# A change to a kernel

A Trainium2 kernel in raw Bass. Each change is traced through the code before it is run; then its result is given, and at the end why.

## The inputs

From the reference program:

~~~python
D_MODEL = 1024
BATCH = 1
SEQ = 256
DEPTH = 2
PLE_DIM = 256
ROPE_THETA = 500000.0
NORM_EPS = 1e-6
Q_BLOCK = 128
DA_HEADS = 4
DA_DQK = 64
DA_DV = 2 * DA_DQK
DA_ROT = DA_DQK // 4
SSD_HEADS = 8
SSD_HEADDIM = 64
SSD_DINNER = SSD_HEADS * SSD_HEADDIM
SSD_GROUPS = 2
SSD_DSTATE = 128
SSD_CONV = 4
SSD_CHUNK = 128
SSD_CONV_DIM = SSD_DINNER + 2 * SSD_GROUPS * SSD_DSTATE
GLA_HEADS = 4
GLA_DK = 64
GLA_DV = 128
GLA_GATE_RANK = 16
GLA_GATE_NORMALIZER = 16.0
GLA_CHUNK = 64
DA_WIDTH = DA_HEADS * DA_DV
GLA_WIDTH = GLA_HEADS * GLA_DV
MIX_WIDTH = DA_WIDTH + SSD_DINNER + GLA_WIDTH
D_FF = -(-8 * D_MODEL // (3 * 256)) * 256
IN_SIZES = (
    DA_HEADS * 2 * DA_DQK,
    DA_HEADS * 2 * DA_DQK,
    DA_WIDTH,
    SSD_DINNER,
    SSD_CONV_DIM,
    SSD_HEADS,
    GLA_HEADS * GLA_DK,
    GLA_HEADS * GLA_DK,
    GLA_WIDTH,
    GLA_WIDTH,
    GLA_GATE_RANK,
)
IN_COLS = sum(IN_SIZES)
IN_SPLITS = tuple(int(v) for v in np.cumsum(IN_SIZES)[:-1])
DEPTH_2 = 1
def setup_inputs(seed=0):
    out = dict(first_inputs(seed))
    for name, value in second_inputs(seed + 1).items():
        if name != "x":
            out[name + "_2"] = value
    return out
def setup_inputs(seed=0):
    import zlib
    import numpy as np
    out = dict(_drawn_inputs(seed))
    spreads = {}
    factors = {'da_q_norm': 3.383,
     'da_k_norm': 4.221,
     'da_lambda_q1': 2.843,
     'da_sub_norm': 3.709,
     'ssd_norm': 2.718,
     'gla_b_gate': 5.251,
     'gla_norm': 3.696,
     'norm1_g_2': 3.499,
     'hg_lower_bounds_2': 3.283,
     'hg_norm_g_2': 5.91,
     'conv_b_2': 3.985,
     'lru_b_r_2': 8.0,
     'lru_b_i_2': 7.051,
     'norm2_g_2': 3.295,
     'b_group_2': 4.441,
     'b_router_2': 5.323,
     'final_g_2': 2.818}
    for name, (base, spread) in spreads.items():
        noise = np.random.default_rng([zlib.crc32(name.encode()), seed]).standard_normal(out[name].shape)
        drawn = base * np.exp(spread * noise) if base else spread * noise
        out[name] = __import__('jax').numpy.asarray(drawn.astype(out[name].dtype))
    for name, factor in factors.items():
        out[name] = (out[name] * factor).astype(out[name].dtype)
    return out
~~~

## The kernel

This version passes the check below. Parts that the changes do not touch are left out, as marked.

~~~python
import math
from contextlib import ExitStack
import concourse.bass as bass
from concourse import mybir
import numpy as np
F32 = mybir.dt.float32
I32 = mybir.dt.int32
ACT = mybir.ActivationFunctionType
ALU = mybir.AluOpType
AX = mybir.AxisListType
P = 128
D = 1024
KD = D // P
SEQ = 256
NT = SEQ // P
DEPTH = 2
EPS = 1e-6
SLOT = 4096
NB = 3
NPS = 8
# ... lines 21 to 29 left out
NM = 16
# ... lines 31 to 33 left out
NG, EPG = 4, 8
NE = NG * EPG
DE = 512
KE = DE // P
SL = 64
PAIRS = NE // 2
NXS = 8
# ... lines 41 to 51 left out
def unit_tiles(first, last):
    return [(("unit", u), 1) for u in range(first, last + 1)]
SECOND_TILES = (
    [("m1", 4), ("hf", 4), ("hq", 2)]
    + [tile for i in range(4) for tile in ((("lx", i), 2), (("lev", i), 2))]
# ... lines 57 to 63 stand in the diff
    for name, count in [("cp", 2)]:
        first[name] = n
# ... lines 66 to 74 left out
        first[name] = n
        n += count
    return first, n
TILE, N_TILES = number_tiles()
ROWS1 = 58
CP1 = dict(an=0, fn=8, cw=16, cb=48, gb=56)
CP2 = dict(n1=0, lb=8, cw=16, cb=48, br=56, bi=64, lam=72)
# ... lines 82 to 89 stand in the diff
    w = d["w_in"][layer].rearrange("(k p) n -> p k n", p=P)
    T = lambda name: TILE[name, layer]
# ... lines 92 to 143 left out
def program(nc, d, out):
    LOADS = first_loads(d, 0) + first_loads(d, 1) + second_loads(d)
# ... lines 146 to 152 left out
    N_LOADS = len(LOADS)
# ... lines 154 to 157 left out
    with ExitStack() as ctx:
        def sb(name, shape, dt=F32):
            return ctx.enter_context(nc.sbuf_tensor(name, shape, dt))
        sems = {}
        def sem(name):
            if name not in sems:
                sems[name] = ctx.enter_context(nc.semaphore(name))
            return sems[name]
        ring = sb("weights", [P, NB, SLOT])
        h = sb("h", [P, NT, D])
        hmeta = sb("h_meta", [P, D])
# ... lines 169 to 175 stand in the diff
        cp2 = sb("cp2", [P, 80])
        gw2 = sb("gw2", [GLA_RANK, DEPTH, 256])
        wrt = sb("wrt", [P, KD, NG + NE])
        ident = sb("ident", [P, P])
        tri = sb("tri", [P, P])
        tri64 = sb("tri64", [P, P])
        ones = sb("ones", [P, P])
# ... lines 183 to 193 left out
        passes = sb("passes", [P, 1], I32)
        place_i = sb("place_i", [P, SL], I32)
# ... lines 196 to 198 left out
        st2 = sb("st2", [P, 64])
        mhalf = sb("mhalf", [P, 64])
        s8 = sb("s8", [P, 32, 32])
        arena = sb("arena", [P, 22400])
        psum = [ctx.enter_context(nc.psum_tensor(f"bank{i}", [P, 512], F32)) for i in range(NPS)]
# ... lines 204 to 206 left out
            def take(self, *shape):
                n = int(np.prod(shape))
                v = arena[:, self.at:self.at + n]
                self.at += n
                assert self.at <= 22400, self.at
                if len(shape) == 2:
                    v = v.rearrange("p (a b) -> p a b", a=shape[0])
                elif len(shape) == 3:
                    v = v.rearrange("p (a b c) -> p a b c", a=shape[0], b=shape[1])
                elif len(shape) == 4:
                    v = v.rearrange("p (a b c e) -> p a b c e", a=shape[0], b=shape[1], c=shape[2])
                return v
# ... lines 219 to 241 left out
        mflat = mix[:, :, :].rearrange("p a b -> p (a b)")
# ... lines 243 to 268 left out
        S = c.take(2, HG_H, P)
# ... lines 270 to 285 left out
        mTt = mflat[:, 1024:3072].rearrange("p (a b) -> p a b", a=KD)
# ... lines 287 to 289 left out
        c = Carve(4 * SLOT)
        yE = c.take(D)
# ... lines 292 to 298 stand in the diff
        hidT = mflat[:, 1152:1664].rearrange("p (k n) -> p k n", k=KE)
        xsE = mflat[:, 1664:2688].rearrange("p (k n) -> p k n", k=KD)
# ... lines 301 to 306 stand in the diff
        def bc1v(layer, name):
            o, n = BC1[name]
            return bc[:, layer * NBC1 + o:layer * NBC1 + o + n]
        def bc2v(name):
            o, n = BC2[name]
            return bc[:, o:o + n]
        def slot(ch, k, n, off=0):
# ... lines 314 to 317 left out
            def next(self, name, by=1):
                self.seen[name] = self.seen.get(name, 0) + by
                return self.seen[name]
        def psum_full(tile):
            return sem(f"psum_full{tile % NPS}")
        def psum_free(tile):
            return sem(f"psum_free{tile % NPS}")
        def fills(tile):
            return tile // NPS + 1
# ... lines 327 to 339 left out
        def _(sp):
            sp.dma_start(h[:, :, :], d["x"][0].rearrange("(t p) n -> p t n", p=P)).then_inc(sem("x_loaded"), 16)
            for ch, (parts, _) in enumerate(LOADS):
                if ch >= NB:
                    kind, at = freed[ch - NB]
# ... lines 345 to 348 left out
                for off, k, nn, src, *part in parts:
                    dst = slot(ch, k, nn, off)
                    if part:
                        dst = dst[:, :, part[0][0]:part[0][1]]
# ... lines 353 to 370 left out
            def ring_free(q):
                kind, at = freed[N_LOADS - NB + q]
# ... lines 373 to 391 left out
            for k in range(KE):
                for e in range(2):
                    i = 6 * PAIRS - 2 + e
                    sp.dma_start(expert_slot[i % NXS][:, D * k:D * k + D], wsrc[4 + e][NE - 2 + e][:, D * k:D * k + D]).then_inc(sem(f"last_down{k}"), 16)
            sp.wait_ge(sem("passes_ready"), 1)
            n_passes = sp.value_load(passes[0:1, 0:1], min_val=1, max_val=MAX_PASSES)
            with sp.If(n_passes > 1):
                with sp.Fori(1, n_passes) as turn:
                    with sp.Fori(0, PAIRS) as i:
                        n = turn * PAIRS + i
                        for c6 in range(6):
                            if c6 % 2 == 0:
# ... lines 404 to 410 stand in the diff
        def _(g):
            n = Counts()
            g.memset(ident[:, :], 0.0).then_inc(sem("g_zero"), 1)
            g.memset(ones[:, :], 1.0).then_inc(sem("g_zero"), 1)
# ... lines 415 to 437 left out
                g.tensor_tensor(st2[:, at:at + cols], st1[:, at:at + cols], mhalf[:, 0:cols], ALU.pow).then_inc(sem("power_done"), 1)
# ... lines 439 to 442 left out
            for layer in range(DEPTH):
# ... lines 444 to 456 left out
                if layer == DEPTH - 1:
                    rsqrt(1, 2)
# ... lines 459 to 465 stand in the diff
                if layer == 0:
                    layer_rows(g, 1, "bc1_loaded")
                    g.dma_start(hmeta[0:NM, :], d["meta_tokens_2"]).then_inc(sem("route_weights_loaded"), 16)
                    g.dma_start(wrt[:, :, 0:NG], d["w_group_2"][0].rearrange("(p k) n -> p k n", p=P),
                                allow_slow_non_contiguous=True).then_inc(sem("route_weights_loaded"), 16)
                    for q in range(NG):
                        g.dma_start(wrt[:, :, NG + EPG * q:NG + EPG * q + EPG], d["w_router_2"][0, q].rearrange("(p k) n -> p k n", p=P),
                                    allow_slow_non_contiguous=True).then_inc(sem("route_weights_loaded"), 16)
# ... lines 474 to 480 left out
        def _(pe):
            n = Counts()
            mm = nc.tensor.matmul
            def claim(tile):
                if tile >= NPS:
                    pe.wait_ge(psum_free(tile - NPS), fills(tile - NPS))
                return psum[tile % NPS]
# ... lines 488 to 505 left out
            def transposes(tile, src, cols, q=P):
                b = claim(tile)
                for j, at in enumerate(cols):
                    ins = nc.tensor.transpose(b[:, q * j:q * j + q], src[0:q, at:at + P], ident[0:q, 0:q])
                ins.then_inc(psum_full(tile), 1)
            def turn(tile, src, t, ready):
                pe.wait_ge(sem(ready), n.next(ready))
                for half in range(2):
                    transposes(tile + 2 * t + half, src[:, t, :], [512 * half + P * j for j in range(4)])
# ... lines 515 to 517 left out
            def rows_out(tile, ch, k_chunks, lhs, apart, first_rows=None, lhs_tile=None, ahead={}):
                banks = [claim(tile + i) for i in range(4)]
                last = k_chunks - 1
                order = [(k, (0, 1)) for k in range(k_chunks - apart)]
                order += [(k, (t,)) for t in range(NT) for k in range(k_chunks - apart, k_chunks)]
                for k, turns in order:
                    c_ = ch + k // 4
                    if k % 4 == 0 and 0 in turns:
                        pe.wait_ge(chunk_full(c_), full_at[c_])
                    if lhs_tile is not None and 0 in turns and k >= k_chunks - NPS:
                        pe.wait_ge(psum_free(lhs_tile + k), fills(lhs_tile + k))
                    if k in ahead and 0 in turns:
                        ahead[k]()
                    if first_rows is not None and turns == (1,) and k == last:
                        first_rows()
                    w = slot(c_, min(4, k_chunks - (k - k % 4)), D)
                    for t in turns:
                        for half in range(2):
                            i = 2 * t + half
                            ins = mm(banks[i][:, :], lhs(k, t), w[:, k % 4, 512 * half:512 * half + 512], start=(k == 0), stop=(k == last))
                            if k == last:
                                ins.then_inc(psum_full(tile + i), 1)
                    if k % 4 == 3 and k != last and 1 in turns:
                        ins.then_inc(sem("chunks_used"), 1)
                return ch + (k_chunks + 3) // 4
# ... lines 543 to 909 left out
            for m in range(KD):
# ... lines 911 to 914 left out
                if m % 2:
                    ins.then_inc(psum_full(TILE["ub"] + m // 2), 1)
# ... lines 917 to 942 stand in the diff
                pe.wait_ge(sem("pick_ready"), n + 1)
                if before is not None:
                    pe.wait_ge(sem("y_ready"), before)
                for q in range(2):
                    for c4 in range(4):
                        for t in range(NT):
                            ins = mm(psum[2 + q][:, P * c4:P * c4 + P], xn[:, t, 512 * q + P * c4:512 * q + P * c4 + P], pick[:, t, :],
                                     start=(t == 0), stop=(t == NT - 1))
                    ins.then_inc(sem("xs_full"), 1)
            def landed(n, c6):
                if isinstance(n, int):
                    at, times = (6 * n + c6) % NXS, (6 * n + c6) // NXS + 1
                    if n < PAIRS - 1 or c6 < 4:
                        pe.wait_ge(sem(f"expert_chunk{at}"), 16 * times)
                else:
                    at = c6
                    before = 6 * PAIRS // NXS
                    pe.wait_ge(sem(f"expert_chunk{at}"), n * 16 + 16 * (1 + before - PAIRS))
                return expert_slot[at]
# ... lines 962 to 967 stand in the diff
                return ins
            def sum_up(n, first, turns=range(NT)):
                pe.wait_ge(sem("y_ready"), n * 2 + 2)
                pe.wait_ge(sem("pickT_ready"), n + 1)
                for t in turns:
                    for half in range(2):
                        ins = mm(psum[4 + 2 * t + half][:, :], pickT[:, P * t:P * t + P], yE[:, 512 * half:512 * half + 512],
                                 start=first, stop=True, skip_group_check=True)
                return ins
# ... lines 977 to 983 stand in the diff
                expand(n, 0, 0).then_inc(sem("gate_full"), 1)
# ... lines 985 to 999 left out
                    pe.wait_ge(sem("xs_ready"), n * 2 + 4)
# ... lines 1001 to 1013 left out
                else:
                    for half in range(2):
# ... lines 1016 to 1022 stand in the diff
                    pe.wait_ge(sem("passes_ready"), 1)
                    n_passes = pe.value_load(passes[0:1, 0:1], min_val=1, max_val=MAX_PASSES)
# ... lines 1025 to 1031 left out
        def _(act):
            n = Counts()
            def copy(dst, tile, src, func=ACT.Copy, **kw):
                act.wait_ge(psum_full(tile), fills(tile))
                act.activation(dst, src, func, **kw).then_inc(psum_free(tile), 1)
# ... lines 1037 to 1162 left out
            def copy_unit(u):
                dst, func = ((ly, ACT.Copy), (ga, ACT.Sigmoid), (gb, ACT.Sigmoid))[u // 4]
# ... lines 1165 to 1197 left out
            act.activation(ra, ra, ACT.Exp).then_inc(sem("a_ready"), 1)
            copy_unit(4)
            act.wait_ge(sem("sq_ready"), n.next("sq_ready"))
# ... lines 1201 to 1209 stand in the diff
                    act.wait_ge(sem("hid_ready"), n)
                act.activation(silE, psum[0][:, :], ACT.Silu).then_inc(sem("sil_ready"), 1)
            for i in range(PAIRS):
                pair(i, True)
            act.wait_ge(sem("passes_ready"), 1)
# ... lines 1215 to 1220 left out
        def _(v):
            n = Counts()
            TT, TS, STT = nc.vector.tensor_tensor, nc.vector.tensor_scalar, nc.vector.scalar_tensor_tensor
            def bank(tile):
                return psum[tile % NPS]
            def rsqrt(cols, width):
                TS(st1[:, 0:cols], st1[:, 0:cols], 1.0 / width, EPS, ALU.mult, ALU.add).then_inc(sem("power_asked"), 1)
                v.wait_ge(sem("power_done"), n.next("power_done"))
            def sum_squares(t):
                nc.vector.tensor_tensor_reduce(out=xn[:, t, :], in0=h[:, t, :], in1=h[:, t, :], scale=1.0, scalar=0.0,
                                               op0=ALU.mult, op1=ALU.add, accum_out=st1[:, t:t + 1]).then_inc(sem("dve_step"), 1)
                v.wait_ge(sem("dve_step"), n.next("dve_step"))
                TS(st1[:, t:t + 1], st1[:, t:t + 1], 1.0 / D, EPS, ALU.mult, ALU.add).then_inc(sem("power_asked"), 1)
            def scaled(t):
                v.wait_ge(sem("power_done"), n.next("power_done"))
                TS(xn[:, t, :], h[:, t, :], st2[:, t:t + 1], None, ALU.mult).then_inc(sem("xn_ready"), 1)
            def scaled_rows(t, gain_row, dst, k):
                v.wait_ge(sem("power_done"), n.next("power_done"))
                STT(dst, h[:, t, :].rearrange("p (j k) -> p j k", k=k), st2[:, t:t + 1], gain_row.rearrange("p (j k) -> p j k", k=k),
                    ALU.mult, ALU.mult).then_inc(sem("xn_ready"), 1)
            def norm_evac(tile, t, gain):
                for half in range(2):
                    k = tile + 2 * t + half
                    v.wait_ge(psum_full(k), fills(k))
                    src = bank(k)[:, :].rearrange("p (j t) -> p j t", j=4)
                    dst = xT[:, 4 * half:4 * half + 4, NM + P * t:NM + P * t + P]
                    if gain is None:
                        nc.vector.tensor_copy(dst, src).then_inc(psum_free(k), 1)
                    else:
                        TT(dst, src, gain[:, 4 * half:4 * half + 4].unsqueeze(2).to_broadcast([P, 4, P]), ALU.mult).then_inc(psum_free(k), 1)
            def add_rows(tile, t):
                for half in range(2):
                    k = tile + 2 * t + half
                    dst = h[:, t, 512 * half:512 * half + 512]
# ... lines 1255 to 1263 left out
                    TT(s_, s_, ppv[:, t, o:o + 512], ALU.mult).then_inc(sem("dve_step"), 1)
                    v.wait_ge(sem("dve_step"), n.next("dve_step"))
                    TT(h[:, t, o:o + 512], h[:, t, o:o + 512], s_, ALU.add).then_inc(sem("dve_step"), 1)
                    v.wait_ge(sem("dve_step"), n.next("dve_step"))
# ... lines 1268 to 1272 left out
            for layer in range(DEPTH):
# ... lines 1274 to 1296 left out
                    nc.vector.tensor_copy(posf[:, :], pos[:, :]).then_inc(sem("dve_step"), 1)
                    v.wait_ge(sem("dve_step"), n.next("dve_step"))
                    TT(ang[:, :, :], posf[:, :].unsqueeze(2).to_broadcast([P, NT, 8]), frq[:, :].unsqueeze(1).to_broadcast([P, NT, 8]), ALU.mult).then_inc(sem("dve_step"), 1)
                    v.wait_ge(sem("dve_step"), n.next("dve_step"))
                    TS(angk[:, :, :], ang[:, :, :], 1.0 / (2 * math.pi), None, ALU.mult).then_inc(sem("dve_step"), 1)
                    v.wait_ge(sem("dve_step"), n.next("dve_step"))
                    TS(angk[:, :, :], angk[:, :, :], 12582912.0, None, ALU.add).then_inc(sem("dve_step"), 1)
                    v.wait_ge(sem("dve_step"), n.next("dve_step"))
                    TS(angk[:, :, :], angk[:, :, :], 12582912.0, None, ALU.subtract).then_inc(sem("dve_step"), 1)
                    v.wait_ge(sem("dve_step"), n.next("dve_step"))
                    for part in (6.28125, 0.0019350051879882812, 3.0199158e-07):
                        STT(ang[:, :, :], angk[:, :, :], -part, ang[:, :, :], ALU.mult, ALU.add).then_inc(sem("dve_step"), 1)
                        v.wait_ge(sem("dve_step"), n.next("dve_step"))
# ... lines 1310 to 1314 left out
                    TT(xn[:, t, :], tm[:, t, 0:1024], tm[:, t, 0:1024], ALU.mult).then_inc(sem("dve_step"), 1)
                    v.wait_ge(sem("dve_step"), n.next("dve_step"))
                    nc.vector.reduce_sum(st1[:, 16 * t:16 * t + 16], xn[:, t, :].rearrange("p (h d) -> p h d", d=DQK), axis=AX.X).then_inc(sem("dve_step"), 1)
                    v.wait_ge(sem("dve_step"), n.next("dve_step"))
                    TS(st1[:, 16 * t:16 * t + 16], st1[:, 16 * t:16 * t + 16], 1.0 / DQK, EPS, ALU.mult, ALU.add).then_inc(sem("power_asked"), 1)
                def qk_turned(t):
                    v.wait_ge(sem("power_done"), n.next("power_done"))
                    TT(qk[t], qk[t], st2[:, 16 * t:16 * t + 16].unsqueeze(2).to_broadcast([P, 16, DQK]), ALU.mult).then_inc(sem("dve_step"), 1)
                    v.wait_ge(sem("dve_step"), n.next("dve_step"))
                    for i, name in enumerate(("gq", "gk")):
                        TT(qk[t][:, 8 * i:8 * i + 8, :], qk[t][:, 8 * i:8 * i + 8, :],
                                bc1v(layer, name).unsqueeze(1).to_broadcast([P, 8, DQK]), ALU.mult).then_inc(sem("dve_step"), 1)
                        v.wait_ge(sem("dve_step"), n.next("dve_step"))
# ... lines 1328 to 1331 left out
                    TT(r[0], x1, c_, ALU.mult).then_inc(sem("dve_step"), 1)
                    v.wait_ge(sem("dve_step"), n.next("dve_step"))
                    TT(r[1], x2, s_, ALU.mult).then_inc(sem("dve_step"), 1)
                    v.wait_ge(sem("dve_step"), n.next("dve_step"))
                    TT(r[2], x2, c_, ALU.mult).then_inc(sem("dve_step"), 1)
                    v.wait_ge(sem("dve_step"), n.next("dve_step"))
                    TT(r[3], x1, s_, ALU.mult).then_inc(sem("dve_step"), 1)
                    v.wait_ge(sem("dve_step"), n.next("dve_step"))
                    TT(x1, r[0], r[1], ALU.subtract).then_inc(sem("dve_step"), 1)
                    v.wait_ge(sem("dve_step"), n.next("dve_step"))
# ... lines 1342 to 1352 left out
                        TS(cx[:, m, :], xbc[:, m, 0:SEQ], cpl[:, 16 + m:17 + m], cpl[:, 48 + m:49 + m], ALU.mult, ALU.add).then_inc(sem("dve_step"), 1)
                        v.wait_ge(sem("dve_step"), n.next("dve_step"))
                        for j in range(1, CONV):
                            STT(cx[:, m, :], xbc[:, m, j:j + SEQ], cpl[:, 16 + 8 * j + m:17 + 8 * j + m], cx[:, m, :], ALU.mult, ALU.add).then_inc(sem("dve_step"), 1)
                            v.wait_ge(sem("dve_step"), n.next("dve_step"))
# ... lines 1358 to 1367 left out
                                TS(dst[:, :, 0:P], src[:, :, 0:P], DQK ** -0.5, None, ALU.mult).then_inc(sem("dve_step"), 1)
                                v.wait_ge(sem("dve_step"), n.next("dve_step"))
# ... lines 1370 to 1372 left out
                    nc.vector.reduce_max(s8[:, 9, 0:8], sc[t], axis=AX.X).then_inc(sem("dve_step"), 1)
                    v.wait_ge(sem("dve_step"), n.next("dve_step"))
# ... lines 1375 to 1379 left out
                    nc.vector.reduce_sum(s8[:, 10, 0:8], s_, axis=AX.X).then_inc(sem("dve_step"), 1)
# ... lines 1381 to 1629 left out
                if layer == 0:
# ... lines 1631 to 1636 left out
                    TT(xf[:, :], xf[:, :], tri[:, :], ALU.mult).then_inc(sem("dve_step"), 1)
                    v.wait_ge(sem("dve_step"), n.next("dve_step"))
                    for i, b in enumerate(LEVELS):
                        TS(lev[:, i, :], xf[:, :], float(b), None, ALU.is_ge).then_inc(sem("dve_step"), 1)
                        v.wait_ge(sem("dve_step"), n.next("dve_step"))
                        STT(lev[:, i, :], xf[:, :], float(2 * b), lev[:, i, :], ALU.is_lt, ALU.mult).then_inc(sem("dve_step"), 1)
# ... lines 1643 to 1648 stand in the diff
                    TT(hid[:, f, :], sil[:, f % 2, :], bank(k)[:, SEQ:2 * SEQ], ALU.mult).then_inc(psum_free(k), 1)
                if layer == DEPTH - 1:
                    k = TILE["mm"]
                    v.wait_ge(psum_full(k), fills(k))
                    TT(xT[:, 0:8, 0:NM], bank(k)[:, 0:P].rearrange("p (k t) -> p k t", k=8),
                            cp2[:, 0:8].unsqueeze(2).to_broadcast([P, 8, NM]), ALU.mult).then_inc(psum_free(k), 1)
# ... lines 1655 to 1680 left out
            def level_diff(i):
                b2 = 2 * LEVELS[i]
                gv = g2.rearrange("p (n b) -> p n b", b=b2)
                w2 = wlev[i % 2].rearrange("p h t -> p (h t)")
# ... lines 1685 to 1770 left out
            for t in range(NT):
# ... lines 1772 to 1774 left out
                if t == 0:
                    v.wait_ge(sem("late_rows_loaded"), 16 * 5)
                TT(oa[:, t, :], oa[:, t, :], bc2v("hgn"), ALU.mult).then_inc(sem("dve_step"), 1)
# ... lines 1778 to 1781 left out
            v.sem_inc(sem("oa_ready"), 1)
            for t in range(NT):
# ... lines 1784 to 1789 stand in the diff
                v.wait_ge(psum_free(TILE["unit", u]), fills(TILE["unit", u]))
            TT(gel, ly, ly, ALU.mult).then_inc(sem("dve_step"), 1)
            v.wait_ge(sem("dve_step"), n.next("dve_step"))
            TS(gel, gel, 0.044715, 1.0, ALU.mult, ALU.add).then_inc(sem("dve_step"), 1)
# ... lines 1794 to 1834 left out
            for i in range(4):
# ... lines 1836 to 1839 left out
                TT(gb[:, 2 * i:2 * i + 2, :], gb[:, 2 * i:2 * i + 2, :], bank(k)[:, :].rearrange("p (m t) -> p m t", m=2), ALU.mult).then_inc(psum_free(k), 1)
                v.wait_ge(psum_free(k), fills(k))
                TT(mTt[:, 2 * i:2 * i + 2, :], ga[:, 2 * i:2 * i + 2, :], gb[:, 2 * i:2 * i + 2, :], ALU.add).then_inc(sem("merged_ready"), 1)
                v.wait_ge(sem("merged_ready"), n.next("merged_ready"))
# ... lines 1844 to 1940 stand in the diff
                for t in range(NT):
                    for e in range(2):
                        r_ = rank[:, t, bass.ds(i * 2 + e, 1)]
                        ins = TS(pick[:, t, SL * e:SL * e + SL], place, r_, None, ALU.is_equal)
                ins.then_inc(sem("pick_ready"), 1)
            def pick_weights(i, n, before):
                if before is not None:
                    v.wait_ge(sem("pickT_full"), before)
                for t in range(NT):
                    for e in range(2):
                        r_ = rank[:, t, bass.ds(i * 2 + e, 1)]
                        g_ = gate[:, t, bass.ds(i * 2 + e, 1)]
                        ins = TS(pickw[:, t, SL * e:SL * e + SL], place, r_, g_, ALU.is_equal, ALU.mult)
                ins.then_inc(sem("pickw_ready"), 1)
# ... lines 1955 to 1961 stand in the diff
                TT(hidE.rearrange("p (m j) -> p j m", m=KE), silE.rearrange("p (j m) -> p j m", m=KE),
# ... lines 1963 to 1968 left out
            def rows_back(n):
# ... lines 1970 to 1981 stand in the diff
                if i + 1 < PAIRS:
                    rows_in(i + 1)
# ... lines 1984 to 2001 left out
            for t in range(NT):
                v.wait_ge(sem("sum_done"), t + 1)
                for half in range(2):
                    dst = h[:, t, 512 * half:512 * half + 512]
# ... lines 2006 to 2032 left out
~~~

## The check

Each version is built for the chip and then run in the instruction-level simulator with its race detector on. The run must end, and the outputs must be finite and agree with the reference within bounds. A version can fail by a data race, a semaphore race, a deadlock, NaN or inf, wrong values, a read of memory that it has not written, or a refusal by the build. The simulator fills memory that was never written with NaN and refuses most reads of bytes that still belong to an earlier tile.

## Change 1, to the kernel above

~~~diff
--- before.py
+++ after.py
@@ -57,7 +57,7 @@
     + [(("hi", 0), 1), (("lev", 4), 2), (("hi", 1), 1), (("lev", 5), 2), ("hkm", 1), ("hk0", 1), (("hi", 2), 1), (("lev", 6), 2),
        (("hog", 0), 1), ("hsm", 1), ("hs0", 1), (("lev", 7), 2), (("hog", 1), 1)]
     + unit_tiles(0, 0) + [("ho", 2)] + unit_tiles(1, 2) + [("oaT", 2)] + unit_tiles(3, 3) + [("lr_r", 8), ("lr_i", 8)]
-    + unit_tiles(4, 11) + [("ua", 4), ("ub", 4), ("wo2", 4), ("m2", 4), ("rt", 1), ("rk", 1)]
+    + unit_tiles(4, 11) + [("ua", 4), ("ub", 4), ("wo2", 4), ("m2", 4), ("rt", 2), ("rk", 2)]
 )
 def number_tiles():
     first, n = {}, 0
@@ -82,8 +82,8 @@
 BC1 = dict(gq=(0, 64), gk=(64, 64), lq1=(128, 64), lk1=(192, 64), lq2=(256, 64), lk2=(320, 64),
            gsub=(384, 128), dtb=(512, 8), alog=(520, 8), dsk=(528, 8), ssdn=(536, 512), glan=(1048, 128))
 NBC1 = 1176
-BC2 = dict(hgn=(0, 512), n2=(512, 1024), fin=(1536, 1024), bg=(2560, 4), brt=(2564, 32))
-NBC2 = 2596
+BC2 = dict(hgn=(0, 512), fin=(512, 1024), bg=(1536, 4), brt=(1540, 32))
+NBC2 = 1572
 def lambda_init(layer):
     return 0.8 - 0.6 * math.exp(-0.3 * layer)
 def first_loads(d, layer):
@@ -169,7 +169,8 @@
         xT = sb("xT", [P, KM, NTOK])
         xn = sb("xn", [P, NT, D])
         mix = sb("mix", [P, NT, MIX])
-        bc = sb("bc", [P, NBC2])
+        bc = sb("bc", [P, max(DEPTH * NBC1, NBC2)])
+        g2c = sb("g2c", [P, KD])
         prow1 = mix[:, 0, 0:P]
         prow2 = mix[:, 0, P:2 * P]
         cp1 = sb("cp1", [P, DEPTH * ROWS1])
@@ -292,7 +293,6 @@
         pickw = c.take(NT, 2 * SL)
         pickT = c.take(NT * P)
         rank = c.take(NT, NE)
-        place = c.take(SL)
         assert c.at <= 22400 - SLOT
         hidE = mflat[:, 128:640]
         silE = mflat[:, 640:1152]
@@ -301,6 +301,14 @@
         pick = mflat[:, 2688:2944].rearrange("p (t n) -> p t n", t=NT)
         gate = mflat[:, 2944:3008].rearrange("p (t n) -> p t n", t=NT)
         chosen = mflat[:, 3008:3072].rearrange("p (t n) -> p t n", t=NT)
+        logits = mflat[:, 0:72].rearrange("p (t e) -> p t e", t=NT)
+        place = s8[:, 28:30, :].rearrange("p a b -> p (a b)")
+        order = s8[:, 27, :]
+        masked = s8[:, 6:8, :]
+        first, second = s8[:, 8:10, :], s8[:, 10:12, :]
+        group = s8[:, 12:14, 0:NG]
+        penalty = s8[:, 12:14, NG:2 * NG]
+        small = s8[:, 14:16, :]
         ring_slots = [ring[:, (N_LOADS - NB + q) % NB, :] for q in range(NB)]
         expert_slot = [early_slot, ring_slots[0], *[arena_slots[:, i, :] for i in range(4)], ring_slots[1], ring_slots[2]]
         assert (6 * PAIRS) % NXS == 0
@@ -404,7 +412,7 @@
                                 chunk_used(n - 1, c6)
                             expert_load(c6, c6, i)
             for t in range(NT):
-                sp.wait_ge(sem("xn_ready"), NT * (2 * DEPTH + 2) + t + 1)
+                sp.wait_ge(sem("xn_ready"), NT * (2 * DEPTH + 1) + t + 1)
                 sp.dma_start(out[0, P * t:P * t + P, :], xn[:, t, :]).then_inc(sem("out_stored"), 16)
             sp.wait_ge(sem("out_stored"), 16 * NT)
         @block.gpsimd
@@ -459,7 +467,8 @@
                 g.wait_ge(sem("ptm_free"), n.next("ptm_free"))
                 g.dma_start(ptm[:, :, :], d["p"][layer, 0].rearrange("(t p) n -> p t n", p=P)).then_inc(sem("p_loaded"), 16)
                 if layer == DEPTH - 1:
-                    for name, key in (("hgn", "hg_norm_g_2"), ("n2", "norm2_g_2"), ("bg", "b_group_2")):
+                    g.dma_start(g2c[:, :], d["norm2_g_2"][0].rearrange("(p k) -> p k", p=P)).then_inc(sem("late_rows_loaded"), 16)
+                    for name, key in (("hgn", "hg_norm_g_2"), ("bg", "b_group_2")):
                         g.dma_start(bc2v(name), d[key][0].partition_broadcast(P)).then_inc(sem("late_rows_loaded"), 16)
                     g.dma_start(bc2v("fin"), d["final_g_2"].partition_broadcast(P)).then_inc(sem("late_rows_loaded"), 16)
                     g.dma_start(bc2v("brt"), d["b_router_2"][0].rearrange("g e -> (g e)").partition_broadcast(P)).then_inc(sem("late_rows_loaded"), 16)
@@ -917,26 +926,38 @@
             ch += 2
             def merged():
                 pe.wait_ge(sem("merged_ready"), n.next("merged_ready"))
-            ch = rows_out(TILE["wo2"], ch, KD, lambda k, t: mTt[:, k, P * t:P * t + P], 2, lambda: turn(TILE["m2"], xn, 0, "xn_ready"),
+            ch = rows_out(TILE["wo2"], ch, KD, lambda k, t: mTt[:, k, P * t:P * t + P], 4,
                           ahead={0: merged, 2: merged, 4: merged, 6: merged})
-            pe.wait_ge(sem("route_weights_loaded"), 16 * 6)
-            pe.wait_ge(sem("late_rows_loaded"), 16 * 5)
-            b = claim(TILE["rt"])
+            assert ch == N_LOADS, (ch, N_LOADS)
+            pe.wait_ge(sem("wrt_ready"), 1)
             for t in range(NT):
-                if t:
-                    turn(TILE["m2"], xn, 1, "xn_ready")
+                for half in range(2):
+                    pe.wait_ge(sem("m2_ready"), n.next("m2_ready"))
+                    transposes(TILE["m2"] + 2 * t + half, xn[:, t, :], [512 * half + P * j for j in range(4)])
                 turned(TILE["m2"], t)
+                b = claim(TILE["rt"] + t)
                 for k in range(KD):
-                    ins = mm(b[:, 64 * t:64 * t + NG + NE], xT[:, k, NM + P * t:NM + P * t + P], wrt[:, k, :], start=(k == 0), stop=(k == KD - 1))
-            ins.then_inc(psum_full(TILE["rt"]), 1)
-            assert ch == N_LOADS, (ch, N_LOADS)
-            pe.wait_ge(sem("chosen_ready"), n.next("chosen_ready"))
+                    ins = mm(b[:, 0:NG + NE], xT[:, k, NM + P * t:NM + P * t + P], wrt[:, k, :], start=(k == 0), stop=(k == KD - 1))
+                ins.then_inc(psum_full(TILE["rt"] + t), 1)
+            pe.wait_ge(sem("chosen_ready"), 1)
             b = claim(TILE["rk"])
-            mm(b[:, 0:NE], tri[:, :], chosen[:, 0, :], start=True, stop=True)
-            mm(b[:, NE:2 * NE], tri[:, :], chosen[:, 1, :], start=True, stop=False)
-            mm(b[:, NE:2 * NE], ones[:, :], chosen[:, 0, :], start=False, stop=True)
-            mm(b[:, 2 * NE:3 * NE], ones[:, :], chosen[:, 0, :], start=True, stop=False)
-            mm(b[:, 2 * NE:3 * NE], ones[:, :], chosen[:, 1, :], start=False, stop=True).then_inc(psum_full(TILE["rk"]), 1)
+            mm(b[:, 0:NE], tri[:, :], chosen[:, 0, :], start=True, stop=True).then_inc(psum_full(TILE["rk"]), 1)
+            b = claim(TILE["rk"] + 1)
+            mm(b[:, 0:NE], ones[:, :], chosen[:, 0, :], start=True, stop=False)
+            pe.wait_ge(sem("chosen_ready"), 2)
+            mm(b[:, 0:NE], tri[:, :], chosen[:, 1, :], start=False, stop=True).then_inc(psum_full(TILE["rk"] + 1), 1)
+            def gather_first(t):
+                pe.wait_ge(sem("first_pick_ready"), t + 1)
+                for q in range(2):
+                    for c4 in range(4):
+                        ins = mm(psum[2 + q][:, P * c4:P * c4 + P], xn[:, t, 512 * q + P * c4:512 * q + P * c4 + P], pick[:, t, :],
+                                 start=(t == 0), stop=(t == NT - 1), skip_group_check=True)
+                    if t == NT - 1:
+                        ins.then_inc(sem("xs_full"), 1)
+            gather_first(0)
+            mm(b[:, NE:2 * NE], ones[:, :], chosen[:, 0, :], start=True, stop=False)
+            mm(b[:, NE:2 * NE], ones[:, :], chosen[:, 1, :], start=False, stop=True).then_inc(sem("count_full"), 1)
+            gather_first(1)
             for i in range(NPS):
                 pe.wait_ge(psum_free(N_TILES - NPS + i), fills(N_TILES - NPS + i))
             def gather(n, before):
@@ -962,6 +983,8 @@
             def expand(n, chunk, bank):
                 w = [landed(n, chunk + e).rearrange("p (k n) -> p k n", k=KD) for e in range(2)]
                 for k in range(KD):
+                    if k == KD // 2 and chunk == 0:
+                        pe.wait_ge(sem("xs_ready"), n * 2 + 2)
                     for e in range(2):
                         ins = mm(psum[bank][SL * e:SL * e + SL, :], xsE[:, k, SL * e:SL * e + SL], w[e][:, k, :],
                                  start=(k == 0), stop=(k == KD - 1), skip_group_check=True)
@@ -977,7 +1000,7 @@
             def pair(n, turn0):
                 if not turn0:
                     gather(n, n * 2)
-                pe.wait_ge(sem("xs_ready"), n * 2 + 2)
+                pe.wait_ge(sem("xs_ready"), n * 2 + 1)
                 if not turn0 or n:
                     pe.wait_ge(sem("hidT_ready"), n)
                     pe.wait_ge(sem("pickT_ready"), n)
@@ -1016,7 +1039,6 @@
                         for k in range(KE):
                             ins = down(half, k)
                         ins.then_inc(sem("y_full"), 1)
-            gather(0, None)
             for i in range(PAIRS):
                 pair(i, True)
                 if i == 0:
@@ -1201,9 +1223,13 @@
             act.activation(th, th, ACT.Sqrt).then_inc(sem("sq_done"), 1)
             for u in range(5, UNITS):
                 copy_unit(u)
-            act.wait_ge(sem("route_exp_asked"), n.next("route_exp_asked"))
-            act.activation(s8[:, 2:4, 0:NG], s8[:, 2:4, 0:NG], ACT.Exp)
-            act.activation(s8[:, 4, 0:2], s8[:, 4, 0:2], ACT.Exp).then_inc(sem("route_exp"), 1)
+            for t in range(NT):
+                for half in range(2):
+                    tile = TILE["m2"] + 2 * t + half
+                    copy(xT[:, 4 * half:4 * half + 4, NM + P * t:NM + P * t + P], tile,
+                         psum[tile % NPS][:, :].rearrange("p (j t) -> p j t", j=4))
+            act.wait_ge(sem("route_exp_asked"), 1)
+            act.activation(small[:, :, 8:8 + NG + 1], small[:, :, 8:8 + NG + 1], ACT.Exp).then_inc(sem("route_exp"), 1)
             def pair(n, turn0):
                 act.wait_ge(sem("gate_full"), n + 1)
                 if not turn0 or n:
@@ -1643,6 +1669,12 @@
                         v.wait_ge(sem("dve_step"), n.next("dve_step"))
                     nc.vector.tensor_copy(lev[:, 7, :], ident[:, :]).then_inc(sem("dve_step"), 1)
                     v.wait_ge(sem("dve_step"), n.next("dve_step"))
+                    nc.vector.tensor_copy(place, place_i[:, :]).then_inc(sem("dve_step"), 1)
+                    v.wait_ge(sem("dve_step"), n.next("dve_step"))
+                    TS(order, place[:, 0:NE], 64.0, None, ALU.subtract).then_inc(sem("dve_step"), 1)
+                    v.wait_ge(sem("dve_step"), n.next("dve_step"))
+                    TS(place, place, 1.0, None, ALU.add).then_inc(sem("dve_step"), 1)
+                    v.wait_ge(sem("dve_step"), n.next("dve_step"))
                 for f in range(KF):
                     k = T("ffn") + f
                     v.wait_ge(sem("silu_done"), n.next("silu_done"))
@@ -1784,6 +1816,7 @@
                 k = TILE["oaT"] + t
                 v.wait_ge(psum_full(k), fills(k))
                 nc.vector.tensor_copy(oaT[:, :, P * t:P * t + P], bank(k)[:, :].rearrange("p (j t) -> p j t", j=4)).then_inc(psum_free(k), 1)
+            TT(wrt[:, :, :], wrt[:, :, :], g2c[:, :].unsqueeze(2).to_broadcast([P, KD, NG + NE]), ALU.mult).then_inc(sem("wrt_ready"), 1)
             lru_conv(6, KD)
             v.sem_inc(sem("xc_ready"), 1)
             for u in range(4):
@@ -1844,97 +1877,87 @@
             for t in range(NT):
                 add_rows(TILE["wo2"], t)
                 sum_squares(t)
-                scaled_rows(t, bc2v("n2"), xn[:, t, :].rearrange("p (k j) -> p j k", k=KD), KD)
-                norm_evac(TILE["m2"], t, None)
-            k = TILE["rt"]
-            v.wait_ge(psum_full(k), fills(k))
-            lg = mflat[:, 0:72].rearrange("p (t e) -> p t e", t=2)
-            bias = bc[:, 2560:2596].unsqueeze(1).to_broadcast([P, NT, NG + NE])
-            TT(lg, bank(k)[:, 0:P].rearrange("p (t e) -> p t e", t=2)[:, :, 0:NG + NE], bias, ALU.add).then_inc(psum_free(k), 1)
-            v.wait_ge(psum_free(k), fills(k))
-            iof = s8[:, 15, 0:8]
-            for i in range(8):
-                v.memset(s8[:, 15, i:i + 1], float(i) - 64.0).then_inc(sem("dve_step"), 1)
-                v.wait_ge(sem("dve_step"), n.next("dve_step"))
+                v.wait_ge(sem("power_done"), n.next("power_done"))
+                for half in range(2):
+                    TS(xn[:, t, 512 * half:512 * half + 512].rearrange("p (k j) -> p k j", k=4),
+                       h[:, t, :].rearrange("p (j k) -> p k j", k=KD)[:, 4 * half:4 * half + 4, :],
+                       st2[:, t:t + 1], None, ALU.mult).then_inc(sem("m2_ready"), 1)
             def first_max(val, w, mx, hot, at):
-                b3 = [P, NT, w]
+                eq = s8[:, 2, 0:w]
                 nc.vector.reduce_max(mx, val, axis=AX.X).then_inc(sem("dve_step"), 1)
                 v.wait_ge(sem("dve_step"), n.next("dve_step"))
-                TT(hot, val, mx.unsqueeze(2).to_broadcast(b3), ALU.is_equal).then_inc(sem("dve_step"), 1)
-                v.wait_ge(sem("dve_step"), n.next("dve_step"))
-                TT(hot, hot, iof[:, 0:w].unsqueeze(1).to_broadcast(b3), ALU.mult).then_inc(sem("dve_step"), 1)
-                v.wait_ge(sem("dve_step"), n.next("dve_step"))
-                nc.vector.tensor_reduce(at, hot, AX.X, ALU.min).then_inc(sem("dve_step"), 1)
-                v.wait_ge(sem("dve_step"), n.next("dve_step"))
-                TT(hot, iof[:, 0:w].unsqueeze(1).to_broadcast(b3), at.unsqueeze(2).to_broadcast(b3), ALU.is_equal).then_inc(sem("dve_step"), 1)
-                v.wait_ge(sem("dve_step"), n.next("dve_step"))
-            gl = lg[:, :, 0:NG]
-            gmx, gat, ghot = s8[:, 5, 0:2], s8[:, 5, 2:4], s8[:, 6:8, 0:NG]
-            first_max(gl, NG, gmx, ghot, gat)
-            TT(s8[:, 2:4, 0:NG], gl, gmx.unsqueeze(2).to_broadcast([P, NT, NG]), ALU.subtract).then_inc(sem("dve_step"), 1)
-            v.wait_ge(sem("dve_step"), n.next("dve_step"))
-            sel = s8[:, 9:11, 0:8]
-            tmp = s8[:, 11:13, 0:8]
-            for g_ in range(NG):
-                dst = sel if g_ == 0 else tmp
-                TT(dst, lg[:, :, NG + EPG * g_:NG + EPG * g_ + EPG], ghot[:, :, g_:g_ + 1].to_broadcast([P, NT, EPG]), ALU.mult).then_inc(sem("dve_step"), 1)
-                v.wait_ge(sem("dve_step"), n.next("dve_step"))
-                if g_:
-                    TT(sel, sel, tmp, ALU.add).then_inc(sem("dve_step"), 1)
-                    v.wait_ge(sem("dve_step"), n.next("dve_step"))
-            m1, a1, h1 = s8[:, 5, 4:6], s8[:, 5, 6:8], s8[:, 13:15, 0:8]
-            m2, a2, h2 = s8[:, 5, 8:10], s8[:, 5, 10:12], s8[:, 16:18, 0:8]
-            first_max(sel, EPG, m1, h1, a1)
-            STT(sel, h1, -3e38, sel, ALU.mult, ALU.add).then_inc(sem("dve_step"), 1)
-            v.wait_ge(sem("dve_step"), n.next("dve_step"))
-            first_max(sel, EPG, m2, h2, a2)
-            TT(s8[:, 4, 0:2], m2, m1, ALU.subtract).then_inc(sem("route_exp_asked"), 1)
-            v.wait_ge(sem("route_exp_asked"), n.next("route_exp_asked"))
-            hs = s8[:, 19:21, 0:8]
-            TT(hs, h1, h2, ALU.add).then_inc(sem("dve_step"), 1)
-            v.wait_ge(sem("dve_step"), n.next("dve_step"))
-            for g_ in range(NG):
-                TT(chosen[:, :, EPG * g_:EPG * g_ + EPG], hs, ghot[:, :, g_:g_ + 1].to_broadcast([P, NT, EPG]), ALU.mult).then_inc(sem("dve_step"), 1)
-                v.wait_ge(sem("dve_step"), n.next("dve_step"))
-            v.sem_inc(sem("chosen_ready"), 1)
-            nc.vector.tensor_copy(place, place_i[:, :]).then_inc(sem("dve_step"), 1)
-            v.wait_ge(sem("dve_step"), n.next("dve_step"))
-            v.wait_ge(sem("route_exp"), n.next("route_exp"))
-            ps_, w1, w2_ = s8[:, 18, 0:2], s8[:, 18, 2:4], s8[:, 18, 4:6]
-            nc.vector.reduce_sum(ps_, s8[:, 2:4, 0:NG], axis=AX.X).then_inc(sem("dve_step"), 1)
-            v.wait_ge(sem("dve_step"), n.next("dve_step"))
-            STT(ps_, s8[:, 4, 0:2], 1.0, ps_, ALU.add, ALU.mult).then_inc(sem("dve_step"), 1)
-            v.wait_ge(sem("dve_step"), n.next("dve_step"))
-            nc.vector.reciprocal(w1, ps_).then_inc(sem("dve_step"), 1)
-            v.wait_ge(sem("dve_step"), n.next("dve_step"))
-            TT(w2_, w1, s8[:, 4, 0:2], ALU.mult).then_inc(sem("dve_step"), 1)
-            v.wait_ge(sem("dve_step"), n.next("dve_step"))
-            TT(h1, h1, w1.unsqueeze(2).to_broadcast([P, NT, 8]), ALU.mult).then_inc(sem("dve_step"), 1)
-            v.wait_ge(sem("dve_step"), n.next("dve_step"))
-            TT(h2, h2, w2_.unsqueeze(2).to_broadcast([P, NT, 8]), ALU.mult).then_inc(sem("dve_step"), 1)
-            v.wait_ge(sem("dve_step"), n.next("dve_step"))
-            TT(h1, h1, h2, ALU.add).then_inc(sem("dve_step"), 1)
-            v.wait_ge(sem("dve_step"), n.next("dve_step"))
-            for g_ in range(NG):
-                TT(gate[:, :, EPG * g_:EPG * g_ + EPG], h1, ghot[:, :, g_:g_ + 1].to_broadcast([P, NT, EPG]), ALU.mult).then_inc(sem("dve_step"), 1)
-                v.wait_ge(sem("dve_step"), n.next("dve_step"))
-            k = TILE["rk"]
-            v.wait_ge(psum_full(k), fills(k))
-            TT(rank, bank(k)[:, 0:2 * NE].rearrange("p (t e) -> p t e", t=NT), chosen, ALU.mult).then_inc(sem("dve_step"), 1)
-            nc.vector.reduce_max(s8[:, 19, 0:1], bank(k)[:, 2 * NE:3 * NE], axis=AX.X).then_inc(psum_free(k), 1)
-            v.wait_ge(psum_free(k), fills(k))
-            v.wait_ge(sem("dve_step"), n.next("dve_step"))
-            TS(rank, rank, float(SL - 1), None, ALU.add).then_inc(sem("dve_step"), 1)
-            v.wait_ge(sem("dve_step"), n.next("dve_step"))
+                STT(eq, val, mx, order[:, 0:w], ALU.is_equal, ALU.mult).then_inc(sem("dve_step"), 1)
+                v.wait_ge(sem("dve_step"), n.next("dve_step"))
+                nc.vector.tensor_reduce(at, eq, AX.X, ALU.min).then_inc(sem("dve_step"), 1)
+                v.wait_ge(sem("dve_step"), n.next("dve_step"))
+                TS(hot, order[:, 0:w], at, None, ALU.is_equal).then_inc(sem("dve_step"), 1)
+                v.wait_ge(sem("dve_step"), n.next("dve_step"))
+            for t in range(NT):
+                k = TILE["rt"] + t
+                v.wait_ge(psum_full(k), fills(k))
+                TT(logits[:, t, :], bank(k)[:, 0:NG + NE], bc[:, BC2["bg"][0]:BC2["bg"][0] + NG + NE], ALU.add).then_inc(psum_free(k), 1)
+                v.wait_ge(psum_free(k), fills(k))
+                gl, sm = logits[:, t, 0:NG], small[:, t, :]
+                first_max(gl, NG, sm[:, 0:1], group[:, t, :], sm[:, 1:2])
+                TS(penalty[:, t, :], group[:, t, :], 3e38, 3e38, ALU.mult, ALU.subtract).then_inc(sem("dve_step"), 1)
+                v.wait_ge(sem("dve_step"), n.next("dve_step"))
+                TT(masked[:, t, :].rearrange("p (g e) -> p g e", g=NG), logits[:, t, NG:].rearrange("p (g e) -> p g e", g=NG),
+                   penalty[:, t, :].unsqueeze(2).to_broadcast([P, NG, EPG]), ALU.add).then_inc(sem("dve_step"), 1)
+                v.wait_ge(sem("dve_step"), n.next("dve_step"))
+                first_max(masked[:, t, :], NE, sm[:, 2:3], first[:, t, :], sm[:, 3:4])
+                STT(masked[:, t, :], first[:, t, :], -3e38, masked[:, t, :], ALU.mult, ALU.add).then_inc(sem("dve_step"), 1)
+                v.wait_ge(sem("dve_step"), n.next("dve_step"))
+                first_max(masked[:, t, :], NE, sm[:, 4:5], second[:, t, :], sm[:, 5:6])
+                TT(chosen[:, t, :], first[:, t, :], second[:, t, :], ALU.add).then_inc(sem("chosen_ready"), 1)
+            def ranks(t):
+                k = TILE["rk"] + t
+                v.wait_ge(sem("chosen_ready"), t + 1)
+                v.wait_ge(psum_full(k), fills(k))
+                TT(rank[:, t, :], bank(k)[:, 0:NE], chosen[:, t, :], ALU.mult).then_inc(sem("dve_step"), 1)
+                v.wait_ge(sem("dve_step"), n.next("dve_step"))
+            def first_picks(t):
+                for e in range(2):
+                    ins = TS(pick[:, t, SL * e:SL * e + SL], place, rank[:, t, e:e + 1], None, ALU.is_equal)
+                ins.then_inc(sem("first_pick_ready"), 1)
+            ranks(0)
+            v.sem_inc(psum_free(TILE["rk"]), 1)
+            first_picks(0)
+            ranks(1)
+            first_picks(1)
+            v.sem_inc(sem("rank_shifted"), 1)
+            v.sem_inc(sem("pick_ready"), 1)
             cnt, np_ = s8[:, 19, 0:1], s8[:, 20, 0:1]
-            v.memset(np_, 1.0).then_inc(sem("dve_step"), 1)
-            v.wait_ge(sem("dve_step"), n.next("dve_step"))
-            for lim in range(SL, SEQ, SL):
-                STT(np_, cnt, float(lim), np_, ALU.is_gt, ALU.add).then_inc(sem("dve_step"), 1)
-                v.wait_ge(sem("dve_step"), n.next("dve_step"))
-            nc.vector.tensor_copy(passes[:, :], np_).then_inc(sem("dve_step"), 1)
-            v.wait_ge(sem("dve_step"), n.next("dve_step"))
-            v.sem_inc(sem("passes_ready"), 1)
+            v.wait_ge(sem("count_full"), 1)
+            nc.vector.reduce_max(cnt, bank(TILE["rk"] + 1)[:, NE:2 * NE], axis=AX.X).then_inc(psum_free(TILE["rk"] + 1), 1)
+            v.wait_ge(psum_free(TILE["rk"] + 1), fills(TILE["rk"] + 1))
+            def gates():
+                for t in range(NT):
+                    TS(small[:, t, 8:8 + NG], logits[:, t, 0:NG], small[:, t, 0:1], None, ALU.subtract)
+                ins = TT(small[:, :, 8 + NG], small[:, :, 4], small[:, :, 2], ALU.subtract)
+                ins.then_inc(sem("route_exp_asked"), 1)
+                v.wait_ge(sem("route_exp"), 1)
+                total, w1, w2 = small[:, :, 16], small[:, :, 17], small[:, :, 18]
+                nc.vector.reduce_sum(total, small[:, :, 8:8 + NG], axis=AX.X).then_inc(sem("dve_step"), 1)
+                v.wait_ge(sem("dve_step"), n.next("dve_step"))
+                STT(total, small[:, :, 8 + NG], 1.0, total, ALU.add, ALU.mult).then_inc(sem("dve_step"), 1)
+                v.wait_ge(sem("dve_step"), n.next("dve_step"))
+                nc.vector.reciprocal(w1, total).then_inc(sem("dve_step"), 1)
+                v.wait_ge(sem("dve_step"), n.next("dve_step"))
+                TT(w2, w1, small[:, :, 8 + NG], ALU.mult).then_inc(sem("dve_step"), 1)
+                v.wait_ge(sem("dve_step"), n.next("dve_step"))
+                for t in range(NT):
+                    TS(gate[:, t, :], first[:, t, :], small[:, t, 17:18], None, ALU.mult).then_inc(sem("dve_step"), 1)
+                    v.wait_ge(sem("dve_step"), n.next("dve_step"))
+                    STT(gate[:, t, :], second[:, t, :], small[:, t, 18:19], gate[:, t, :], ALU.mult, ALU.add).then_inc(sem("dve_step"), 1)
+                    v.wait_ge(sem("dve_step"), n.next("dve_step"))
+            def count_passes():
+                v.memset(np_, 1.0).then_inc(sem("dve_step"), 1)
+                v.wait_ge(sem("dve_step"), n.next("dve_step"))
+                for lim in range(SL, SEQ, SL):
+                    STT(np_, cnt, float(lim), np_, ALU.is_gt, ALU.add).then_inc(sem("dve_step"), 1)
+                    v.wait_ge(sem("dve_step"), n.next("dve_step"))
+                nc.vector.tensor_copy(passes[:, :], np_).then_inc(sem("passes_ready"), 1)
+                v.wait_ge(sem("passes_ready"), 1)
             def pick_rows(i, n, before):
                 if before is not None:
                     v.wait_ge(sem("xs_full"), before)
@@ -1955,7 +1978,8 @@
             def rows_in(n):
                 for q in range(2):
                     v.wait_ge(sem("xs_full"), n * 2 + q + 1)
-                    nc.vector.tensor_copy(xsE[:, 4 * q:4 * q + 4, :], psum[2 + q][:, :].rearrange("p (k n) -> p k n", k=4)).then_inc(sem("xs_ready"), 1)
+                    TT(xsE[:, 4 * q:4 * q + 4, :], psum[2 + q][:, :].rearrange("p (k n) -> p k n", k=4),
+                       g2c[:, 4 * q:4 * q + 4].unsqueeze(2).to_broadcast([P, 4, P]), ALU.mult).then_inc(sem("xs_ready"), 1)
             def hidden(n):
                 v.wait_ge(sem("sil_ready"), n + 1)
                 v.wait_ge(sem("up_full"), n + 1)
@@ -1970,12 +1994,11 @@
                 for half in range(2):
                     v.wait_ge(sem("y_full"), n * 2 + half + 1)
                     nc.vector.tensor_copy(yE[:, 512 * half:512 * half + 512], psum[2 + half][:, :]).then_inc(sem("y_ready"), 1)
-            TS(rank, rank, float(SL), None, ALU.subtract).then_inc(sem("rank_shifted"), 1)
-            v.wait_ge(sem("rank_shifted"), 1)
-            pick_rows(0, 0, None)
+            rows_in(0)
+            pick_rows(1, 1, None)
+            gates()
             pick_weights(0, 0, None)
-            rows_in(0)
-            pick_rows(1, 1, 2)
+            count_passes()
             n_passes = v.value_load(passes[0:1, 0:1], min_val=1, max_val=MAX_PASSES)
             for i in range(PAIRS):
                 hidden(i)
~~~

### Trace

1. Hunks in order.
   - Tiles: `rt` and `rk` grow from 1 to 2 each.
   - `BC2`: drops `n2`, so `NBC2` is 1572, and `bc` becomes `max(2*1176, 1572)` = 2352 wide. New `g2c` is [P,8].
   - Views: `place` moves from the arena to `s8` rows 28:30. `order`, `masked`, `first`, `second`, `group`, `penalty`, `small` are `s8` views, and `logits` is `mflat[:, 0:72]`.
   - SP: the `xn_ready` base drops by NT.
   - GpSimd: `g2c` load replaces the `n2` load.
   - PE: `rows_out` gets apart 4. New `wrt_ready` and `m2_ready` waits, two `rt` banks, two `rk` banks, `gather_first`, `count_full`.
   - PE: `expand` and `pair` split the `xs_ready` wait; `gather(0, None)` goes.
   - ACT: copies `m2` to `xT`; one Exp over `small[:, :, 8:13]`.
   - DVE: builds `place` and `order` early, scales `wrt` by `g2c`, routes per t, and `rows_in` multiplies by `g2c`.

2. Loads. Is the count on `late_rows_loaded` still 80? `g2c`, `hgn`, `bg`, `fin`, `brt` make five, and DVE waits `16 * 5` in the `oa` loop before the `wrt` product. `bg` at 1536 and `brt` at 1540 are adjacent, so the 36-wide bias slice holds both. `wrt` itself needs `route_weights_loaded`; PE's `16 * 6` wait is removed. `hmeta` shares that semaphore with the five `wrt` loads, so its consumer needs all 96, but that wait lies in left-out lines; nothing printed decides it.

3. Layout. `xn[512*half + 128k + j]` receives `h[8j + 4*half + k]`. Transposed chunk c = 4*half+k then has feature 8p+c on partition p, which matches `wrt` and `g2c` loaded as `(p k)`. Folding the gain into `wrt` and into `xsE[:, 4q:4q+4, :]` is algebraically right.

4. `xn_ready`. Two increments vanish with `scaled_rows` for `n2`; 2*DEPTH+2 becomes 2*DEPTH+1 row pairs. The SP count agrees.

5. `rows_out` with apart 4. The order is k=0..3 with both turns, then t=0 with k=4..7, then t=1 with k=4..7. `ahead` at 0, 2, 4, 6 fires while 0 is in turns, so four merged waits precede each first use. At k=3, turns are (0,1), so `chunks_used` still increments once. This closes.

6. `m2`. DVE increments `m2_ready` four times, and PE waits 1..4 before each transpose group. ACT waits `psum_full`, copies, and increments `psum_free`; `turned` takes over from there. PE matmuls start and complete in program order, so older PE reads of `xT` precede these transposes and so ACT's writes.

7. `first_max`. `order` is -64..-33, made while `place` is 0..63, before `place` becomes 1..64. `eq` is order at the maxima and 0 elsewhere; min gives the first index. `masked` stays near -3e38 for other groups, finite. The chosen expert gets another -3e38 once from a logit near 0. No overflow arises. Rank is 1-based, 0 if unchosen; `place` 1..64 never matches 0. This agrees with the old subtraction of SL after adding SL-1.

8. `rk`. Bank `rk+1` columns 0:32 hold `ones*chosen0 + tri*chosen1`; one group, closed before the next starts. Counts go to columns 32:64 afterwards. Is that second write ordered with DVE's `ranks(1)` read of columns 0:32? PE passes `first_pick_ready >= 1`, incremented before `ranks(1)`, then runs eight matmuls and writes `b[:, NE:2 * NE]`. Nothing makes that write wait for `ranks(1)`. The bytes are disjoint, but bank and quadrants are the same. By issue times the short DVE read has its own wait for `psum_full(rk+1)` ahead, already due, against eight fp32 matmuls. It is a possible bank conflict, not a certain overlap.

9. `gather_first`, traced by hand on bank 2 (q=0).
   - t=0: c4=0 runs with `start=(t == 0)` True. The Trainium skill's PSUM page states that a first matmul clears the written-bits of the whole 2 KiB bank over the quadrants it writes, then sets the bits of its own columns. Columns 0:128 are written, bits set.
   - c4=1, start True: the bank's bits are cleared again, including those of 0:128; only 128:256 are set.
   - c4=2 likewise. After c4=3 only columns 384:512 have bits set. Data of all four remain.
   - t=1: c4=0 with start False finds its bits clear, so it overwrites columns 0:128 with the t=1 product. c4=1 and c4=2 overwrite too. c4=3 adds.
   - Bank 3 (q=1) repeats the same pattern.

10. Could the two-step order be harmless? The old `gather` ran t innermost, so each slice's start and its accumulating matmul were neighbours, with no other start between. In `gather_first` four groups are open at once in one bank on the same 128 partitions. The same page warns that a second first matmul makes the first group's next one overwrite, with no error raised. `skip_group_check=True` also drops the group check here. So for feature chunks k=0,1,2 and 4,5,6 the t=0 part is lost.

11. Effect. For pair 0, slots filled by tokens 0..127 pick nothing from t=1, so those slots become 0 in six of eight chunks of `xsE`. `expand` then sees a quarter of the features for experts 0 and 1, and the result reaches `h` through `sum_up`. All values stay finite, since overwritten sums are valid products. Pairs 1..15 use the old `gather` and are right.

12. Remaining places. `rows_in(0)` waits `xs_full` 1 and 2, both raised after t=1, so `pick_rows(1, 1, None)` cannot overwrite `pick` under PE. `pick_ready` starts at 1 by `sem_inc`, then reaches 2 for `gather(1)`. In `expand`, chunks 4..7 wait `n*2+2`, matching `rows_in`. All `psum_free` of the last eight tiles (m2 4, rt 2, rk 2) are incremented, so no hang appears. Bank numbers of those tiles rest on a left-out base.

13. Weighing. The bank sharing of step 8 is a possible race by order alone, without certain overlap in time. The lost accumulation of steps 9 to 11 occurs on every schedule, raises no error, and alters output rows of each token in 0..127 routed to expert 0 or 1. The forecast is finite but wrong outputs.

Verdict before the run: it gives wrong values (chance of passing: 8 in 100).

### Result

The version failed with a data race.

~~~text
PsumBankConflict: PSUM bank conflict (core 0): DVE READ(bank1) and the earlier PE WRITE(bank1) both use PSUM bank 1, partitions 0-31, and nothing orders them: the earlier instruction is PE instruction #2678 and engine DVE is only synchronized with PE instructions through #2669.
Prior Instruction I-3921 :  PE Matmult out=[dt.float32@bank1_set+32:[[512, 128], [1, 32]]] in=[dt.float32@mix_set+3008:[[3072, 128], [1, 32]], dt.float32@ones_set:[[128, 128], [1, 128]]] start_tensor_calc=True stop_tensor_calc=False tile_size=(128, 128) tile_position=(0, 0) 
Current Instruction I-7992 : DVE TensorTensor wait:S[psum_full1]>=42 out=[dt.float32@arena_set+17952:[[22400, 128], [1, 32]]] in=[dt.float32@bank1_set:[[512, 128], [1, 32]], dt.float32@mix_set+3040:[[3072, 128], [1, 32]]] op=AluOpType.mult  update:S[dve_step]++1
~~~

## Trying a fix

Step 8 found it: PE's I-3921 is the first count matmul, columns 32:64 of bank 1; DVE's I-7992 is `ranks(1)`. The count must follow `first_pick_ready` 2, which `gather_first(1)` awaits. Steps 9 to 11's repeated starts are mended too.

~~~diff
--- before.py
+++ after.py
@@ -952,11 +952,11 @@
                     for c4 in range(4):
                         ins = mm(psum[2 + q][:, P * c4:P * c4 + P], xn[:, t, 512 * q + P * c4:512 * q + P * c4 + P], pick[:, t, :],
-                                 start=(t == 0), stop=(t == NT - 1), skip_group_check=True)
+                                 start=(t == 0 and c4 == 0), stop=(t == NT - 1), skip_group_check=True)
                     if t == NT - 1:
                         ins.then_inc(sem("xs_full"), 1)
             gather_first(0)
+            gather_first(1)
             mm(b[:, NE:2 * NE], ones[:, :], chosen[:, 0, :], start=True, stop=False)
             mm(b[:, NE:2 * NE], ones[:, :], chosen[:, 1, :], start=False, stop=True).then_inc(sem("count_full"), 1)
-            gather_first(1)
             for i in range(NPS):
                 pe.wait_ge(psum_free(N_TILES - NPS + i), fills(N_TILES - NPS + i))
~~~

`first_picks(1)` follows the waited read in `ranks(1)`, so its increment orders the count behind that read. DVE reaches `count_full` afterwards, so no cycle arises. One start per bank leaves the other three slices' bits clear: t=0 overwrites, t=1 adds. No count or space changes. The remaining risk is a later race, or a clash in left-out lines over the moved `s8` views, which the first stop hid. Chance of passing: 77 in 100.

The patched version passed the check.

The run confirms that the patched version passes; it was not run on a chip. The patch cures the conflict. It gives up the count's place between the two gathers, so DVE's `count_full` wait now also follows `gather_first(1)`; `rows_in(0)` already waited for `xs_full`, which `gather_first(1)` raises. No run tested the single-start hunk alone. "The count must follow `first_pick_ready` 2" is too narrow: any DVE signal that is raised once the read in `ranks(1)` is done, and that PE awaits before the count, would order it.

## Why change 1 failed

Accesses by two engines to one bank and quadrant need an order, even on disjoint columns. Before the change, `.then_inc(psum_full(TILE["rk"]), 1)` stood on the last count matmul, so DVE read only after all five. After it, `psum_full(TILE["rk"] + 1)` is raised before the count, and the count follows only `first_pick_ready` 1, which is raised before `ranks(1)` reads.

The Trainium skill's PSUM page says such accesses at once raise `PSUM_COLLISION`, and reads can return wrong data. So a chip is exposed; whether these two overlap in time there was not tested.

The trace in hindsight. Step 13 went wrong, not the search. Step 8 quoted both sides and found that "Nothing makes that write wait for `ranks(1)`", then discounted it as "not a certain overlap" by guessing instruction durations. The check runs a race detector, and estimated time does not enter. A missing order, met before any output is compared, should have ranked first, as a forecast of a data race.

Steps 9 to 11 name a second fault. By the PSUM page that reasoning holds, but the run stopped earlier, so its wrong values were never seen. The patched version does not have it: `start=(t == 0 and c4 == 0)` clears each bank once.

Step 13's "each token" is also too wide: a token whose rank for that expert exceeds `SL` matches no entry of `place` in the first pass, and later passes use the old `gather`.

To carry over. When a change adds or moves an access to a PSUM bank, and another engine reads or writes the same bank and quadrant, look for a chain of waits that orders the two. Disjoint columns and an estimate of which comes first do not close the question under a race detector.
